# A change to a kernel

A Trainium2 kernel in raw Bass. Each change is traced through the code before it is run; then its result is given, and at the end why.

## The inputs

From the reference program:

~~~python
D_MODEL = 1024
BATCH = 1
SEQ = 512
DEPTH = 2
DEC_BATCH = 8
DEC_SEQ = 4
PAST_LEN = 4096
PAGE_SIZE = 128
D_FF = 2816
ML_HEADS = 4
ML_DK = 128
ML_DV = D_MODEL // ML_HEADS
GLA_HEADS = 4
GLA_DK = 128
GLA_DV = D_MODEL // GLA_HEADS
GLA_RANK = 16
GLA_TAU = 16.0
LRU_WIDTH = D_MODEL
LRU_BLOCKS = 8
LRU_BW = LRU_WIDTH // LRU_BLOCKS
LRU_C = 8.0
CONV_W = 4
CHUNK = 64
N_BRANCH = 3
EPS = 1e-6
ML_QK = ML_HEADS * ML_DK
GLA_QK = GLA_HEADS * GLA_DK
SPLITS = (ML_QK, ML_QK, D_MODEL, D_MODEL, 2 * ML_HEADS, GLA_QK, GLA_QK, D_MODEL, D_MODEL, GLA_RANK, LRU_WIDTH, LRU_WIDTH, N_BRANCH * D_MODEL)
D_IN = ML_QK * 2 + D_MODEL * 2 + 2 * ML_HEADS + GLA_QK * 2 + D_MODEL * 2 + GLA_RANK + LRU_WIDTH * 2 + N_BRANCH * D_MODEL
kernel_name = 'hybrid_mlstm_gla_rglru_macaron_step'
F32 = jnp.float32
~~~

The reference program's inputs, by name, type and shape:

~~~text
x_prompt: float32 [1, 512, 1024]
x_sample: float32 [8, 4, 1024]
state_mlstm_C: float32 [2, 8, 4, 256, 128]
state_mlstm_n: float32 [2, 8, 4, 128]
state_mlstm_m: float32 [2, 8, 4]
state_gla_S: float32 [2, 8, 4, 128, 256]
state_lru_h: float32 [2, 8, 1024]
state_lru_conv: float32 [2, 8, 3, 1024]
norm_ffn1: float32 [2, 1024]
w_ffn1_in: float32 [2, 1024, 5632]
w_ffn1_out: float32 [2, 2816, 1024]
norm_mix: float32 [2, 1024]
w_in: float32 [2, 1024, 11288]
b_ml_if: float32 [2, 8]
g_ml_norm: float32 [2, 1024]
w_gla_lr2: float32 [2, 16, 512]
b_gla_gate: float32 [2, 512]
g_gla_norm: float32 [2, 1024]
w_conv: float32 [2, 4, 1024]
b_conv: float32 [2, 1024]
w_lru_a: float32 [2, 8, 128, 128]
b_lru_a: float32 [2, 1024]
w_lru_i: float32 [2, 8, 128, 128]
b_lru_i: float32 [2, 1024]
lru_lambda: float32 [2, 1024]
w_out: float32 [2, 1024, 1024]
norm_ffn2: float32 [2, 1024]
w_ffn2_in: float32 [2, 1024, 5632]
w_ffn2_out: float32 [2, 2816, 1024]
norm_final: float32 [1024]
~~~

## The kernel

This version passes the check below. Parts that the changes do not touch are left out, as marked.

~~~python
from contextlib import ExitStack
import concourse.bass as bass
from concourse import mybir
F32 = mybir.dt.float32
F32R = mybir.dt.float32r
I32 = mybir.dt.int32
ALU = mybir.AluOpType
ACT = mybir.ActivationFunctionType
ds = bass.ds
P = 128
D = 1024
KT = D // P
DEPTH = 2
T = 512
SEQS, TS = 8, 4
NS = SEQS * TS
N = T + NS
HALF = N // 2
FF = 2816
HEADS = 4
DK = 128
DV = D // HEADS
C = 128
NC = T // C
# ... lines 25 to 27 left out
NL = len(LEVELS)
# ... lines 29 to 50 left out
V_CONV, V_BCONV, V_BA, V_BI, V_LAM, V_BGLA = 40, 72, 80, 88, 96, 104
V_COLS = 108
V_FIRST = DEPTH * V_COLS
V_ALL = V_FIRST + KT
# ... lines 55 to 60 left out
class Chain:
    def __init__(self, eng, sem, ready):
        self.eng, self.sem, self.ready, self.n = eng, sem, ready, 0
        self.spare = eng.alloc_register(f"{sem.name}_spare")
        eng.reg_mov(self.spare, 1)
    def hold(self):
        self.eng.reg_alu(self.spare, self.spare, 1, ALU.max)
    def end(self):
        self.eng.wait_ge(self.ready, self.spare)
    def restart(self):
        self.hold()
        self.eng.sem_clear(self.sem)
        self.n = 0
    def link(self, ins):
        self.n += 1
        ins.then_inc(self.sem, 1)
        self.eng.wait_ge(self.sem, self.n)
CONST_LOADS = 13
def trunk(nc, x_T, w_up1, w_down1, w_mix, w_gates, w_o, w_up2, w_down2, vec, b_if, w_lr2, w_ra, w_ri, consts, level_masks,
          m0, c0, n0, s0, h0, conv0, o_y, o_pc, o_pm, o_ps, o_ph, o_pconv,
          o_sc, o_sn, o_sm, o_ss, o_sh, o_sconv, rows_dram):
    with ExitStack() as ctx:
        def sb(name, shape, dt=F32, where=ctx):
            return where.enter_context(nc.sbuf_tensor(name, shape, dt))
        def sem(name):
            return ctx.enter_context(nc.semaphore(name))
# ... lines 87 to 92 left out
        V = sb("vectors", [P, V_ALL])
# ... lines 94 to 100 left out
        xg = sb("xg", [P, N])
# ... lines 102 to 112 left out
        wSs = sb("wSs", [P, NS])
        reset = sb("reset", [P, N])
# ... lines 115 to 130 left out
        qT = sb("qT", [P, N], where=heads)
        kT = sb("kT", [P, N], where=heads)
        qs = sb("qs", [P, N], where=heads)
        val = sb("val", [P, NC + 1, DV + P], where=heads)
        seven = sb("seven", [P, NL, N], where=heads)
# ... lines 136 to 143 left out
        CS = sb("CS", [P, SEQS, DV], where=heads)
# ... lines 145 to 151 left out
        lr2 = sb("lr2", [P, P], where=heads)
# ... lines 153 to 175 left out
        Q = psum("mix", [P, 4, 512])
# ... lines 177 to 199 left out
        root_done = sem("root_done")
        head_samples = sem("head_samples")
# ... lines 202 to 209 left out
        a_scores, a_kw, a_u, a_c = sem("a_scores"), sem("a_weights"), sem("a_update"), sem("a_state")
        a_den, a_out, a_h, a_us = sem("a_denominator"), sem("a_out"), sem("a_h"), sem("a_sample_update")
# ... lines 212 to 217 stand in the diff
        b_u, b_c, b_out, b_h = sem("b_update"), sem("b_state"), sem("b_out"), sem("b_h")
        b_us, b_sq, b_sqs, b_var = sem("b_sample_update"), sem("b_squares"), sem("b_square_sum"), sem("b_var")
# ... lines 220 to 227 left out
        RB, SI, EM, Ex = seven[:, 0:4, :], seven[:, 4, :], seven[:, 5, :], seven[:, 6, :]
        glr = xg[64:80, :]
        kh, bc, eb = sq, acc, sd
        rr, aa = sd, (sq, xg)
        first_sq = (sq, xg)
        def halves(ap):
            return ap.rearrange("p (a b) -> p a b", a=2)
        def banks(p):
            return p[:, :, 0:HALF]
        block = ctx.enter_context(nc.Block())
        @block.sync
        def _(sp):
            sp.dma_start(V[:], vec).then_inc(vec_loaded, 16)
# ... lines 241 to 245 left out
            def ffn(L, first, w_up, w_down, gates=False):
                n = L * LAYER_BLOCKS + first
                up = down = 0
                for half, tiles in enumerate(FF_HALVES):
                    if gates and half == 1:
                        sp.dma_start(gstage[:], w_gates[L]).then_inc(gate_loaded, 16)
                    with sp.Fori(0, tiles // 2) as i:
# ... lines 253 to 256 left out
                    with sp.Fori(0, KT // 2) as i:
# ... lines 258 to 262 left out
            with sp.Fori(0, DEPTH) as L:
                ffn(L, 0, w_up1, w_down1, gates=True)
                with sp.Fori(0, MIX_BLOCKS // 2) as i:
                    for j in range(2):
                        load(L * LAYER_BLOCKS + i * 2 + (BLK_MIX + j), j, w_mix[L, i * 2 + j])
                with sp.Fori(0, OUT_BLOCKS // 2) as i:
# ... lines 269 to 301 left out
        def _(pe):
            def three_pass(out, lhs, rhs, first, last):
                (lh, ll), (rh, rl) = lhs, rhs
                for a, b, f, z in ((lh, rh, first, False), (ll, rh, False, False), (lh, rl, False, last)):
                    mm = [pe.matmul(out(h), a(h), b(h), start=f, stop=z) for h in range(2)]
# ... lines 307 to 309 left out
            def tile(t, slot, k_tiles, width, col, act=(xh, xl), weights=(wh, wl), late=None, fresh=None,
# ... lines 311 to 315 left out
                for k in ks:
# ... lines 317 to 321 left out
                    mm = three_pass(lambda h: p[:, h, 0:HALF],
# ... lines 323 to 325 left out
                if ks[-1] == k_tiles - 1:
                    mm.then_inc(tile_done, count)
            def norm_squares():
                pe.wait_ge(const_loaded, 16 * CONST_LOADS)
                for h in range(2):
                    mm = pe.matmul(Q[:, h, 0:HALF], ones[:], acc[:, h * HALF:(h + 1) * HALF], start=True, stop=True)
# ... lines 332 to 359 left out
            def value_tiles(t, j):
                for which, starts in enumerate(([c * C for c in range(NC)], [N - C])):
                    pe.wait_ge(tile_free, t + which + 1)
                    for c, tok in enumerate(starts):
                        out = pair[which][:, c // 2, c % 2 * DV:(c % 2 + 1) * DV]
                        for k in range(KT):
                            for a, b, f, z in ((xh, wh, k == 0, False), (xl, wh, False, False),
                                               (xh, wl, False, k == KT - 1)):
                                mm = pe.matmul(out, a[:, k, tok:tok + C], b[:, j, k * DV:(k + 1) * DV],
                                               start=f, stop=z)
                    mm.then_inc(tile_done, 1)
# ... lines 371 to 381 left out
            def gate_block(L):
# ... lines 383 to 387 left out
                for c in range(NC + 1):
                    tok = c * C if c < NC else N - C
                    mm = pe.matmul(Q[:, 2, c:c + 1], acc[:, tok:tok + C], ones[:, 0:1], start=True, stop=True)
                mm.then_inc(norm_sum, 1)
            def sample_states(b_, v, out_col, lhs_of):
                for s_ in range(SEQS):
                    mm = pe.matmul(Q[:, b_, out_col + s_ * TS:out_col + (s_ + 1) * TS], lhs_of(s_, v),
                                   qs[:, T + s_ * TS:T + (s_ + 1) * TS], start=False, stop=s_ == SEQS - 1,
                                   skip_group_check=True)
                return mm
            def sample_updates(pair_, b_, done):
                for e in range(2):
                    mm = pe.matmul(Q[:, b_, e * DV:(e + 1) * DV], Kws[:, 2 * pair_ + e, :], V4[:],
                                   start=True, stop=True)
                mm.then_inc(done, 1)
            def column_sum(src, b_, done):
                for h in range(2):
                    mm = pe.matmul(Q[:, b_ + h, 0:HALF], ones[:], src[:, h * HALF:(h + 1) * HALF], start=True, stop=True)
                mm.then_inc(done, 1)
            def mlstm_head(L, i, first=False):
# ... lines 408 to 415 left out
                pe.wait_ge(root_done, L * (2 * HEADS) + i + 1)
                pe.wait_ge(head_samples, taken)
                for c in range(NC):
                    sl = slice(c * C, (c + 1) * C)
                    pe.matmul(Q[:, 0, sl], kT[:, sl], qT[:, sl], start=True, stop=True)
# ... lines 421 to 425 left out
                mm = pe.matmul(Q[0:NS, 2, 0:NS], kT[:, sm], qT[:, sm], start=True, stop=True)
                if first:
                    pe.wait_ge(a_row, L + 1)
                    for c in range(NC + 1):
                        row = merged[0:HEADS, 3, :]
                        m = C if c < NC else NS
                        mm = pe.matmul(Q[0:m, 2, 200 + c * HEADS:200 + (c + 1) * HEADS], row[:, c * C:c * C + m],
                                       ident[0:HEADS, 0:HEADS], start=True, stop=True)
                mm.then_inc(a_scores, 1)
                def updates():
                    pe.wait_ge(a_kw, B + 1)
                    for c in range(NC):
                        pe.matmul(Q[:, c, 0:DV + P], Kw[:, c, :], val[:, c, :], start=True, stop=True).then_inc(a_u, 1)
                def sample_out(v):
# ... lines 440 to 442 left out
                    pe.matmul(Q[:, 3, SM + v * NS:SM + (v + 1) * NS], val[:, NC, v * P:(v + 1) * P],
                              wSs[:], start=True, stop=False, skip_group_check=True)
                    if v < 2:
                        sample_states(3, v, SM + v * NS, lambda s_, v_: CS[:, s_, v_ * P:(v_ + 1) * P])
                pair_block(n + 2, t + 4, 0, updates,
                           ((), ((KT - 2, lambda: sample_out(0)),)))
                def over_chunks(v):
                    vs = slice(v * P, (v + 1) * P)
                    for c in range(NC):
                        sl = slice(c * C, (c + 1) * C)
                        mm = pe.matmul(Q[:, v, sl], val[:, c, vs], wS[:, sl], start=True, stop=c == 0)
                        if c:
                            mm = pe.matmul(Q[:, v, sl], Cst[:, c - 1, vs], qs[:, sl], start=False, stop=True)
                    return mm
# ... lines 457 to 459 left out
                pe.matmul(Q[:, 3, SM + 2 * NS:SM + 3 * NS], ones[:], qn[:], start=False, stop=True,
                          skip_group_check=True)
# ... lines 462 to 473 left out
                pair_block(n + 3, t + 6, 1, mean, ((), ((2, lambda: sample_updates(1, 3, a_us)), (6, third))))
                pe.wait_ge(a_sqs, B + 1)
# ... lines 476 to 491 stand in the diff
                sm = slice(T, N)
                def ring(r):
                    if r >= 4:
                        pe.wait_ge(b_took, B * 10 + (r - 3))
# ... lines 496 to 501 stand in the diff
                            sl = slice(c * C, (c + 1) * C)
                            lhs, rhs = (kT[:, sl], qT[:, sl]) if r == 0 else (seven[:, r - 1, sl], seven[:, r - 1, sl])
                            mm = pe.matmul(Q[:, q, sl], lhs, rhs, start=True, stop=True)
                        mm.then_inc(b_ring, 1)
                    q = ring(NL + 1)
                    for c in range(NC):
                        sl = slice(c * C, (c + 1) * C)
                        mm = pe.transpose(Q[:, q, sl], kh[:, sl], ident[:])
                    mm.then_inc(b_ring, 1)
                    q = ring(NL + 2)
                    pe.transpose(Q[0:NS, q, P:2 * P], kh[:, sm], ident[:])
                    pe.matmul(Q[0:NS, q, 0:NS], kT[:, sm], qT[:, sm], start=True, stop=True)
                    for e in range(NLS):
                        lv = seven[:, NL - NLS + e, sm]
                        mm = pe.matmul(Q[0:NS, q, (e + 1) * NS:(e + 2) * NS], lv, lv, start=True, stop=True)
                    mm.then_inc(b_ring, 1)
                pair_block(n + 2, t + 4, 0, scores)
                pe.wait_ge(b_took, B * 10 + 10)
                for c in range(NC):
# ... lines 521 to 531 stand in the diff
                            sl = slice(c * C, (c + 1) * C)
                            mm = pe.matmul(Q[:, v, sl], val[:, c, vs], wS[:, sl], start=True, stop=c == 0)
# ... lines 534 to 539 stand in the diff
                taken = L * (8 * HEADS) + i * 4 + (4 * HEADS + 1)
                pe.wait_ge(b_sqs, B + 1)
                sample_updates(1, 2, b_us)
# ... lines 543 to 547 left out
            def lru_pair(L, i, j2):
# ... lines 549 to 551 left out
                def gates(j):
# ... lines 553 to 556 left out
                    for w_, b_ in ((wra, 0), (wri, 2)):
                        for h in range(2):
                            mm = pe.matmul(Q[:, b_ + h, 0:HALF], w_[:, 2 * j2 + j, :], xc[:, j, h * HALF:(h + 1) * HALF],
                                           start=True, stop=True)
                    mm.then_inc(l_ri, 1)
# ... lines 562 to 566 left out
            with pe.Fori(0, DEPTH) as L:
                ffn(L, 0, 0, 0, L * (3 * KT) + KT)
                gate_block(L)
# ... lines 570 to 577 stand in the diff
                with pe.Fori(0, OUT_BLOCKS // 2) as i:
                    for j in range(2):
                        n = L * LAYER_BLOCKS + i * 2 + (BLK_OUT + j)
# ... lines 581 to 590 left out
        def _(act):
            chain = Chain(act, act_chain, init_done)
            act.dma_start(x[:, 0:KT // 2, :], x_T[:, 0:KT // 2, :]).then_inc(x_loaded[0], 16)
            act.wait_ge(init_done, 1)
            def ln_1p_exp_neg_abs(dst, src, done):
                chain.link(act.activation(dst, src, ACT.Abs))
                chain.link(act.activation(dst, dst, ACT.Exp, scale=-1.0))
                act.activation(dst, dst, ACT.Ln, bias=one_t[0:dst.shape[0], :]).then_inc(done, 1)
# ... lines 599 to 602 left out
            def high_part(m, g_col):
                act.activation(xh[:, m, :], x[:, m, :], ACT.Copy, scale=V[:, ds(g_col, 1)]).then_inc(xh_ready, 1)
            act.wait_ge(vec_loaded, 16)
            for m in range(KT):
# ... lines 607 to 611 left out
                if m in (1, 4):
                    first = m // 4
                    act.wait_ge(block_loaded[first], 16)
                    act.activation(wh[:, first, :], stage[:, first, :], ACT.Copy).then_inc(hi_done, 1)
            def decay_rates():
                for l in range(DEPTH):
                    ln_1p_exp_neg_abs(c8[:, l * KT:(l + 1) * KT],
                                      V[:, l * V_COLS + V_LAM:l * V_COLS + V_LAM + KT], c8_in)
            def norm_root(k, tokens_too=False):
# ... lines 621 to 623 left out
                act.activation(halves(sd[:]), banks(Q[:, 0:2]), ACT.Sqrt, bias=eps_t[:],
# ... lines 625 to 631 left out
            def ffn(L, first, first_tile, norm, g_col, gates=False, last=False):
                nh = L * (LAYER_BLOCKS // 2) + first // 2
                t = L * LAYER_TILES + first_tile
                norm_root(norm)
                for half, tiles in enumerate(FF_HALVES):
# ... lines 637 to 658 left out
                    with act.Fori(0, KT // 2 - 1) as i:
                        down(i, tiles * P)
                    down(KT // 2 - 1, 0 if last and half == 1 else 2 * D)
# ... lines 662 to 670 left out
            def head_root():
                act.activation(halves(hsq[:, 1, :]), banks(Q[:, 0:2]), ACT.Sqrt, bias=eps_t[:],
                               scale=1.0 / DV).then_inc(root_done, 1)
            def load_rows(i):
                act.dma_start(RB[:, 0:3, :].rearrange("p a b -> p (a b)"),
                              spread(rows_dram[ds(i, 1), 0:3 * N], 0, P)).then_inc(a_rows, 16)
            def mlstm_head(L, i, first=False, last=False):
# ... lines 678 to 685 left out
                act.dma_start(CS[:], c0[L, i]).then_inc(a_cs, 16)
                act.dma_start(nS[:, 0, :], n0[L, i]).then_inc(a_cs, 16)
                if first:
                    split_hi(nh + 1, 0, t + 1, 2 * D)
                act.wait_ge(a_exin, B + 1)
                for c in range(NC):
                    sl = slice(c * C, (c + 1) * C)
                    act.activation(Ex[:, sl], Ex[:, sl], ACT.Exp, bias=cols[:, ds(i + c * HEADS, 1)])
                act.activation(Ex[0:NS, T:N], Ex[0:NS, T:N], ACT.Exp,
                               bias=cols[0:NS, ds(i + NC * HEADS, 1)]).then_inc(a_ex, 1)
                if not first:
                    split_hi(nh + 1, 0, t + 1, 2 * D)
                if not last:
# ... lines 699 to 711 left out
                act.wait_ge(a_var, B + 1)
                head_root()
# ... lines 714 to 729 stand in the diff
                act.wait_ge(b_diff, B + 1)
                inv = 1.0 / 16.0
                act.activation(seven[:, 0:NL - NLS, 0:T], seven[:, 0:NL - NLS, 0:T], ACT.Exp, scale=inv)
                act.activation(seven[:, NL - NLS:NL, :], seven[:, NL - NLS:NL, :], ACT.Exp, scale=inv)
                act.activation(eb[:], bc[:], ACT.Exp, scale=inv)
                act.activation(kh[:], kh[:], ACT.Exp, scale=inv).then_inc(b_exp, 1)
                split_hi(nh + 1, 1, t + 3, 2 * D)
                gates = gate_tiles(t + 4)
                next(gates)
                split_hi(nh + 2, 0, t + 5, 2 * D)
                act.wait_ge(b_c, B * NC + NC)
                act.dma_start(o_ps[L, i], Cst[:, NC - 1, 0:DV]).then_inc(state_stored, 16)
# ... lines 742 to 747 stand in the diff
                head_root()
                act.wait_ge(head_samples, L * (8 * HEADS) + i * 4 + (4 * HEADS + 5))
                act.dma_start(o_ss[L, i], CS[:]).then_inc(state_stored, 16)
            def lru_pair(L, i, j2):
# ... lines 752 to 754 left out
                def gates(j):
                    k = pr * 2 + j
                    g = L * V_COLS + i * 4 + (2 * j2 + j)
# ... lines 758 to 760 left out
                    act.activation(halves(rr[:]), banks(Q[:, 0:2]), ACT.Sigmoid, bias=V[:, ds(g + V_BA, 1)])
                    act.activation(halves(ii[:, j]), banks(Q[:, 2:4]), ACT.Sigmoid,
                                   bias=V[:, ds(g + V_BI, 1)]).then_inc(l_sig, 1)
                    act.wait_ge(l_sig, k + 2)
                    c = L * KT + i * 4 + (2 * j2 + j)
                    act.activation(aa[j][:], rr[:], ACT.Exp, scale=c8[:, ds(c, 1)])
                    act.activation(tt[:, j], rr[:], ACT.Tanh, scale=nc8[:, ds(c, 1)]).then_inc(l_at, 1)
# ... lines 768 to 784 left out
            def mix(L):
                norm_root(L * 3 + 1, tokens_too=True)
                chain.restart()
                act.wait_ge(gate_in, L + 1)
                ln_1p_exp_neg_abs(merged[0:HEADS, 6, :], merged[0:HEADS, 5, :], gate_ln)
# ... lines 790 to 794 left out
                act.dma_start(lr2[64:80, :], w_lr2[L, 0]).then_inc(b_lr, 16)
                load_rows(0)
                mlstm_head(L, 0, first=True)
# ... lines 798 to 806 stand in the diff
                act.dma_start(cv0[:], conv0[L]).then_inc(l_vec, 16)
                for i in range(KT // 4):
# ... lines 809 to 815 left out
                with act.Fori(0, OUT_BLOCKS // 2) as i:
                    for j in range(2):
                        t = L * LAYER_TILES + i * 4 + (TILE_OUT + 2 * j)
                        for e in range(2):
                            squares(t + e, i * 4 + 2 * j + e, L * V_COLS + i * 4 + (V_FFN2 + 2 * j + e))
                        split_hi(L * (LAYER_BLOCKS // 2) + i + (BLK_OUT // 2 + 1), j, t + 1, 2 * D)
            for L in range(DEPTH):
                ffn(L, 0, 0, L * 3, L * V_COLS + V_MIX, gates=True)
                mix(L)
                ffn(L, BLK_FFN2, TILE_FFN2, L * 3 + 2, L * V_COLS + V_NEXT, last=L == DEPTH - 1)
            chain.end()
            norm_root(3 * DEPTH)
        @block.vector
        def _(dve):
            chain = Chain(dve, dve_chain, init_done)
            link = chain.link
            tt_, ts_, stt = dve.tensor_tensor, dve.tensor_scalar, dve.scalar_tensor_tensor
            rs2 = halves(rstd[:])
            def tile_ready(t):
                dve.wait_ge(tile_done, t + 3)
            def take(t, slot, dst, scale=None):
                tile_ready(t)
                if scale is None:
                    ins = tt_(halves(dst), banks(pair[slot]), rs2, ALU.mult)
                else:
                    ins = stt(halves(dst), banks(pair[slot]), scale, rs2, ALU.mult, ALU.mult)
                ins.then_inc(tile_free, 1)
                dve.wait_ge(tile_free, t + 3)
            def split_lo(n, slot, width):
                dve.wait_ge(hi_done, n + 1)
                tt_(wl[:, slot, 0:width], stage[:, slot, 0:width], wh[:, slot, 0:width].bitcast(F32),
                    ALU.subtract).then_inc(split_done, 1)
            def prepare(m, g_col, n_sq, squares=sq):
                dve.wait_ge(xh_ready, n_sq + 1)
                stt(xl[:, m, :], x[:, m, :], V[:, ds(g_col, 1)], xh[:, m, :].bitcast(F32), ALU.mult, ALU.subtract)
                dve.wait_ge(sq_ready, n_sq + 1)
                tt_(acc[:], acc[:], squares[:], ALU.add).then_inc(acc_ready, 1)
                dve.wait_ge(acc_ready, n_sq + 1)
            def residual(t, slot, m, scale):
                tile_ready(t)
                stt(halves(x[:, m, :]), banks(pair[slot]), scale, halves(x[:, m, :]),
                    ALU.mult, ALU.add).then_inc(tile_free, 1)
                dve.wait_ge(tile_free, t + 3)
            def clear_acc():
                chain.restart()
                link(dve.memset(acc[:], 0.0))
            def reciprocal_norm(k):
                dve.wait_ge(sd_ready, k + 1)
                chain.restart()
                link(dve.reciprocal(rstd[:], sd[:]))
            def ffn(L, first, first_tile, h_base, norm, g_col, gates=False, last=False):
# ... lines 867 to 870 left out
                for half, tiles in enumerate(FF_HALVES):
                    def up(i, width):
                        chain.restart()
                        for j in range(2):
# ... lines 875 to 881 left out
                            tt_(hl[:, i * 2 + j, :], hp[:], hi.bitcast(F32), ALU.subtract).then_inc(h_done, 1)
# ... lines 883 to 890 left out
                    if gates and half == 1:
                        dve.wait_ge(gate_hi, L + 1)
                        tt_(gwl, gstage[:], gwh.bitcast(F32), ALU.subtract).then_inc(gate_split, 1)
# ... lines 894 to 909 left out
            dve.memset(t8[:], 0.0).then_inc(root_done, 1)
            dve.wait_ge(root_done, 1)
# ... lines 912 to 923 left out
            def decay_rates():
                dve.wait_ge(c8_in, DEPTH)
                for l in range(DEPTH):
                    s_ = slice(l * KT, (l + 1) * KT)
# ... lines 928 to 932 left out
            def gate_rows(L):
# ... lines 934 to 938 left out
                tt_(halves(glr), g[64:80], rs2[64:80], ALU.mult).then_inc(tile_free, 1)
                link(ts_(R[4], R[4], bif[:, ds(L, 1), 0], None, ALU.add))
                ts_(R[5], R[5], bif[:, ds(L, 1), 1], None, ALU.add).then_inc(gate_in, 1)
# ... lines 942 to 944 left out
                tt_(R[3], R[4], R[5], ALU.subtract).then_inc(a_row, 1)
# ... lines 946 to 974 left out
            def take_sample_values(t):
                tile_ready(t)
                v_ = val[0:NS, NC, 0:DV]
                ts_(v_, pair[1][C - NS:C, 0, 0:DV], rstdT[C - NS:C, NC:NC + 1], None, ALU.mult).then_inc(tile_free, 1)
# ... lines 979 to 1009 left out
            def sample_states(decay, pair_, b_, updated, B, number):
                dve.wait_ge(updated, B * 4 + (pair_ + 1))
                for e in range(2):
                    s_ = 2 * pair_ + e
                    k = T + s_ * TS + TS - 1
                    ins = stt(CS[:, s_, :], CS[:, s_, :], decay[:, k:k + 1], Q[:, b_, e * DV:(e + 1) * DV],
                              ALU.mult, ALU.add)
                ins.then_inc(head_samples, 1)
                dve.wait_ge(head_samples, number * 4 + (pair_ + 2))
            def square_sum(squared, k, done):
                dve.wait_ge(squared, k + 1)
                tt_(hsq[:, 0, :], hsq[:, 0, :], hsq[:, 1, :], ALU.add).then_inc(done, 1)
                dve.wait_ge(done, k + 1)
            def merge_head(i, first, number, done=None):
                dve.wait_ge(root_done, number + 2)
# ... lines 1025 to 1036 left out
            def mlstm_head(L, i, first=False):
# ... lines 1038 to 1050 left out
                link(tt_(Ex[:, 0:T].rearrange("p (c t) -> p c t", c=NC),
                         RB[:, 0, 0:T].rearrange("p (c t) -> p c t", c=NC),
                         spread(neg_p[:].unsqueeze(1), 1, NC), ALU.add))
                ins = tt_(Ex[0:NS, T:N], RB[0:NS, 0, T:N], neg_s[:], ALU.add)
                if first:
# ... lines 1056 to 1060 left out
                link(tt_(qs[:], qT[:], SI, ALU.mult))
                if not first:
# ... lines 1063 to 1068 left out
                link(tt_(wSs[0:NS], Ex[0:NS, T:N], Q[0:NS, 2, 0:NS], ALU.mult))
                link(dve.tensor_reduce(w1[0:NS], Ex[0:NS, T + TS - 1:N:TS], mybir.AxisListType.X, ALU.add))
                link(ts_(Kf[0:NS], Q[0:NS, 2, NS:NS + P], w1[0:NS], None, ALU.mult))
# ... lines 1072 to 1083 left out
                if not first:
# ... lines 1085 to 1088 left out
                for sl, den in ((slice(0, T), Q[:, 2, :]), (slice(T, N), Q[:, 3, SM + 2 * NS:SM + 3 * NS])):
                    link(stt(tg[:, sl], den, -1.0, EM[:, sl], ALU.mult, ALU.max))
# ... lines 1091 to 1095 left out
                link(tt_(nS[:, 1, :], nS[:, 1, :], Q[:, 3, SM + 3 * NS:SM + 3 * NS + SEQS], ALU.add))
                dve.wait_ge(a_out, B + 1)
                link(tt_(Hh[:, :, 0:T], Q[:, 0:2, :], spread(tg[:, 0:T].unsqueeze(1), 1, 2), ALU.mult))
                tt_(wS[:], Hh[:, 0, :], Hh[:, 1, :], ALU.add).then_inc(a_h, 1)
                take_gate(L, i, t + 6, 0, 0, acts + 2, "branch", gcol)
                dve.wait_ge(a_mean, B + 1)
                for v in range(2):
                    ins = stt(halves(Hh[:, v, :]), banks(Q[:, 0:2]), -1.0 / DV, halves(Hh[:, v, :]), ALU.mult, ALU.add)
                ins.then_inc(a_hc, 1)
                sample_states(SI, 0, 2, a_us, B, number)
                sample_states(SI, 1, 3, a_us, B, number)
                square_sum(a_sq, B, a_sqs)
                take_gate(L, i, t + 7, 1, 1, acts + 3, "branch", gcol + 1)
                link(tt_(Hh[:], Hh[:], Gm[:], ALU.mult))
# ... lines 1110 to 1116 stand in the diff
                t = L * LAYER_TILES + i * HEAD_TILES + (TILE_MIX + GATE_TILES + HEADS * HEAD_TILES)
# ... lines 1118 to 1131 stand in the diff
                    bv = bc[:, 0:m_].rearrange("p (n a h) -> p n a h", a=2, h=h_)
                    ev = seven[:, l, 0:m_].rearrange("p (n a h) -> p n a h", a=2, h=h_)
                    mid = spread(bv[:, :, 0, h_ - 1:h_], 2, h_)
                    tt_(ev[:, :, 1, :], bv[:, :, 1, :], mid, ALU.subtract)
                    ins = tt_(ev[:, :, 0, :], mid, bv[:, :, 0, :], ALU.subtract)
                link(ins)
                bp = bc[:, 0:T].rearrange("p (c t) -> p c t", c=NC)
                bs = bc[:, T:N].rearrange("p (c t) -> p c t", c=SEQS)
# ... lines 1140 to 1145 stand in the diff
                for l in range(NL):
                    if l == NL // 2:
# ... lines 1148 to 1150 left out
                    ev = seven[:, l, 0:m_].rearrange("p (n a h) -> p n a h", a=2, h=h_)
                    for a, src in ((1, qT), (0, kT)):
                        sv = src[:, 0:m_].rearrange("p (n a h) -> p n a h", a=2, h=h_)
                        tt_(ev[:, :, a, :], ev[:, :, a, :], sv[:, :, a, :], ALU.mult)
                tt_(qs[:], qT[:], eb[:], ALU.mult)
# ... lines 1156 to 1162 left out
                def level(r):
# ... lines 1164 to 1168 left out
                    else:
                        chain.hold()
# ... lines 1171 to 1178 left out
                As = wSs[0:NS]
# ... lines 1180 to 1183 left out
                dve.wait_ge(b_took, B * 10 + 10)
                take_gate(L, i, t + 5, 1, 1, acts + 1, "silu", None)
# ... lines 1186 to 1197 stand in the diff
                take_gate(L, i, t + 7, 1, 1, acts + 3, "branch", gcol + 1,
                          between=lambda: (sample_states(eb, 1, 2, b_us, B, number),
                                           sample_states(eb, 2, 3, b_us, B, number)))
# ... lines 1201 to 1206 stand in the diff
                t = L * LAYER_TILES + i * 12 + (TILE_MIX + GATE_TILES + 2 * HEADS * HEAD_TILES + 6 * j2)
                chain.restart()
                def at(j):
                    return i * 4 + (2 * j2 + j)
                def take_x(j):
                    tile_ready(t + j)
                    tt_(lxp[:, j, 3:3 + HALF], pair[j][:, 0, 0:HALF], rstd[:, 0:HALF], ALU.mult)
                    tt_(lxp[:, j, 3 + HALF:3 + T], pair[j][:, 1, 0:T - HALF], rstd[:, HALF:T], ALU.mult)
                    tt_(lxs[:, j, :, 3:3 + TS],
                        pair[j][:, 1, T - HALF:HALF].rearrange("p (s t) -> p s t", t=TS),
# ... lines 1217 to 1220 left out
                def conv(j):
                    col = L * V_COLS + i * 4 + (2 * j2 + j)
                    xs = xc[:, j, T:N].rearrange("p (s t) -> p s t", t=TS)
                    w = [V[:, ds(col + (V_CONV + KT * a), 1)] for a in range(4)]
                    b = V[:, ds(col + V_BCONV, 1)]
                    ts_(xc[:, j, 0:T], lxp[:, j, 0:T], w[0], b, ALU.mult, ALU.add)
                    link(ts_(xs, lxs[:, j, :, 0:TS], w[0], b, ALU.mult, ALU.add))
                    for a in range(1, 4):
                        stt(xc[:, j, 0:T], lxp[:, j, a:a + T], w[a], xc[:, j, 0:T], ALU.mult, ALU.add)
                        ins = stt(xs, lxs[:, j, :, a:a + TS], w[a], xs, ALU.mult, ALU.add)
# ... lines 1231 to 1235 left out
                def recur(j):
# ... lines 1237 to 1239 left out
                    stt(tt[:, j], hseq[:, j, :], 1.0, tt[:, j], ALU.add, ALU.mult).then_inc(l_min, 1)
# ... lines 1241 to 1246 left out
                    link(tt_(ii[:, j, starts], ii[:, j, starts], t8[:], ALU.add))
                    link(dve.memset(aa[j][:, starts], 0.0))
                    link(dve.tensor_tensor_scan(hseq[:, j, :], aa[j][:], ii[:, j], 0.0, ALU.mult, ALU.add))
                    dve.tensor_copy(ph[:, ds(at(j), 1)], hseq[:, j, T - 1:T])
                    link(dve.tensor_copy(sh[:, at(j), :], hseq[:, j, T + TS - 1:N:TS]))
                def take_y(v):
                    take(t + 2 + v, v, lyg[:, v, :])
# ... lines 1254 to 1268 left out
                take(t + 4, 0, tt[:, 0])
                recur(1)
                take(t + 5, 1, tt[:, 1])
                split(4)
                def merge(v):
# ... lines 1274 to 1276 left out
                    link(tt_(tt[:, v], tt[:, v], merged[:, at(v), :], ALU.add))
                    link(dve.tensor_copy(mh[:, at(v), :], tt[:, v]))
                    tt_(ml[:, at(v), :], tt[:, v], mh[:, at(v), :].bitcast(F32), ALU.subtract).then_inc(m_ready, 1)
                    dve.wait_ge(m_ready, pr * 2 + (v + 1))
                return merge
            def mix(L):
# ... lines 1283 to 1288 left out
                chain.restart()
                link(dve.memset(val[:, :, DV:DV + P], 1.0))
                link(dve.memset(val[:, NC, 0:DV], 0.0))
                link(dve.memset(Kf[:], 0.0))
                mlstm_head(L, 0, first=True)
                chain.hold()
                with dve.Fori(1, HEADS) as i:
# ... lines 1296 to 1303 stand in the diff
                link(dve.memset(lxp[:, :, 0:3], 0.0))
                merge = None
# ... lines 1306 to 1313 left out
                with dve.Fori(0, OUT_BLOCKS // 2) as i:
                    chain.restart()
                    for j in range(2):
                        for e in range(2):
                            m = i * 4 + (2 * j + e)
                            residual(L * LAYER_TILES + TILE_OUT + m, e, m, 1.0)
                            prepare(m, L * V_COLS + V_FFN2 + m, L * (3 * KT) + 2 * KT + m)
                        split_lo(L * LAYER_BLOCKS + i * 2 + (BLK_OUT + 2 + j), j, 2 * D)
                dve.wait_ge(state_stored, L * (16 * STORES) + 16 * STORES)
            for L in range(DEPTH):
                ffn(L, 0, 0, 0, L * 3, L * V_COLS + V_MIX, gates=True)
                mix(L)
                ffn(L, BLK_FFN2, TILE_FFN2, sum(FF_HALVES), L * 3 + 2, L * V_COLS + V_NEXT, last=L == DEPTH - 1)
            reciprocal_norm(3 * DEPTH)
            chain.end()
            for m in range(KT):
                g = (DEPTH - 1) * V_COLS + V_NEXT + m
                stt(x[:, m, :], x[:, m, :], V[:, g:g + 1], rstd[:], ALU.mult, ALU.mult).then_inc(y_ready, 1)
def _layout(inputs):
# ... lines 1333 to 1341 left out
    def down(w):
        w = w.reshape(DEPTH, FF // P, P, KT, P).transpose(0, 3, 2, 1, 4)
        b = np.zeros((DEPTH, 2 * KT, P, FF_HALVES[0] * P), f)
        first = 0
        for h, n in enumerate(FF_HALVES):
            b[:, h * KT:(h + 1) * KT, :, 0:n * P] = w[:, :, :, first:first + n].reshape(DEPTH, KT, P, n * P)
            first += n
# ... lines 1349 to 1354 left out
    qk, g8, r16 = HEADS * DK, 2 * HEADS, a["w_gla_lr2"].shape[1]
# ... lines 1356 to 1358 left out
    for q, k, v, o, br in ((mq, mk, mv, mo, 0), (gq, gk, gv, gg, 1)):
        for h in range(HEADS):
            c1, c2 = slice(h * DK, (h + 1) * DK), slice(h * DV, (h + 1) * DV)
# ... lines 1362 to 1436 left out
~~~

## The check

Each version is built for the chip and then run in the instruction-level simulator with its race detector on. The run must end, and the outputs must be finite and agree with the reference within bounds. A version can fail by a data race, a semaphore race, a deadlock, NaN or inf, wrong values, a read of memory that it has not written, or a refusal by the build. The simulator fills memory that was never written with NaN and refuses most reads of bytes that still belong to an earlier tile.

## Change 1, to the kernel above

~~~diff
--- before.py
+++ after.py
@@ -212,6 +212,7 @@
         a_mean, a_hc, a_sq, a_sqs = sem("a_mean"), sem("a_centred"), sem("a_squares"), sem("a_square_sum")
         a_var = sem("a_var")
         a_row, a_keys, b_keys = sem("a_exponent_row"), sem("a_sample_keys"), sem("b_sample_keys")
+        b_outs = sem("b_sample_out")
         b_lr, b_cs = sem("b_lr_loaded"), sem("b_state_loaded")
         b_z, b_zin, b_ln, b_diff, b_exp = sem("b_z"), sem("b_z_in"), sem("b_ln"), sem("b_diff"), sem("b_exp")
         b_fac, b_ring, b_took = sem("b_factors"), sem("b_ring_full"), sem("b_ring_took")
@@ -476,16 +477,19 @@
                 column_sum(hsq[:, 0], 0, a_var)
                 pe.wait_ge(head_samples, taken + 2)
                 sample_updates(3, 3, a_us)
-            def gla_head(L, i):
+            def decays(B, b_):
+                pe.wait_ge(b_lr, B * 16 + 16)
+                for h in range(2):
+                    mm = pe.matmul(Q[:, b_ + h, 0:HALF], lr2[64:80, :], xg[64:80, h * HALF:(h + 1) * HALF],
+                                   start=True, stop=True)
+                mm.then_inc(b_z, 1)
+            def gla_head(L, i, first=False, last=False):
                 B = L * HEADS + i
                 n = L * LAYER_BLOCKS + i * HEAD_BLOCKS + (BLK_MIX + HEADS * HEAD_BLOCKS)
                 t = L * LAYER_TILES + i * HEAD_TILES + (TILE_MIX + GATE_TILES + HEADS * HEAD_TILES)
-                pe.wait_ge(b_lr, B * 16 + 16)
-                pe.wait_ge(root_done, L * (2 * HEADS) + HEADS + 1 + i)
-                for h in range(2):
-                    mm = pe.matmul(Q[:, h, 0:HALF], lr2[64:80, :], xg[64:80, h * HALF:(h + 1) * HALF],
-                                   start=True, stop=True)
-                mm.then_inc(b_z, 1)
+                if first:
+                    pe.wait_ge(root_done, L * (2 * HEADS) + HEADS + 1 + i)
+                    decays(B, 2)
                 pair_block(n, t, 0)
                 block_ready(n + 1)
                 value_tiles(t + 2, 1)
@@ -496,6 +500,7 @@
                     return r % 4
                 def scores():
                     pe.wait_ge(b_fac, B + 1)
+                    pe.wait_ge(root_done, L * (2 * HEADS) + HEADS + 1 + i)
                     for r in range(NL + 1):
                         q = ring(r)
                         for c in range(NC):
@@ -521,11 +526,8 @@
                     pe.matmul(Q[:, c, 0:DV], Kw[:, c, :], val[:, c, 0:DV], start=True, stop=True).then_inc(b_u, 1)
                 def outputs():
                     pe.wait_ge(b_c, B * NC + NC)
-                    pe.wait_ge(b_cs, B * 16 + 16)
-                    for v in range(2):
-                        pe.matmul(Q[:, 2, v * NS:(v + 1) * NS], val[:, NC, v * P:(v + 1) * P], wSs[:],
-                                  start=True, stop=False, skip_group_check=True)
-                        sample_states(2, v, v * NS, lambda s_, v_: CS[:, s_, v_ * P:(v_ + 1) * P])
+                    if not last:
+                        decays(B + 1, 2)
                     for v in range(2):
                         vs = slice(v * P, (v + 1) * P)
                         for c in range(NC):
@@ -534,6 +536,14 @@
                             if c:
                                 mm = pe.matmul(Q[:, v, sl], Cst[:, c - 1, vs], qs[:, sl], start=False, stop=True)
                     mm.then_inc(b_out, 1)
+                    pe.wait_ge(b_cs, B * 16 + 16)
+                    if not last:
+                        pe.wait_ge(b_zin, B + 2)
+                    for v in range(2):
+                        pe.matmul(Q[:, 2, v * NS:(v + 1) * NS], val[:, NC, v * P:(v + 1) * P], wSs[:],
+                                  start=True, stop=False, skip_group_check=True)
+                        mm = sample_states(2, v, v * NS, lambda s_, v_: CS[:, s_, v_ * P:(v_ + 1) * P])
+                    mm.then_inc(b_outs, 1)
                     pe.wait_ge(b_keys, B + 1)
                     sample_updates(0, 3, b_us)
                 pair_block(n + 3, t + 6, 1, outputs)
@@ -570,8 +580,10 @@
                 mlstm_head(L, 0, first=True)
                 with pe.Fori(1, HEADS) as i:
                     mlstm_head(L, i)
-                with pe.Fori(0, HEADS) as i:
+                gla_head(L, 0, first=True)
+                with pe.Fori(1, HEADS - 1) as i:
                     gla_head(L, i)
+                gla_head(L, HEADS - 1, last=True)
                 with pe.Fori(0, KT // 4) as i:
                     lru_pair(L, i, 0)
                     lru_pair(L, i, 1)
@@ -714,16 +726,20 @@
                 act.wait_ge(head_samples, L * (8 * HEADS) + i * 4 + 5)
                 act.dma_start(o_sc[L, i], CS[:]).then_inc(state_stored, 16)
                 act.dma_start(o_sn[L, i], nS[:, 1, :]).then_inc(state_stored, 16)
-            def gla_head(L, i, last=False):
+            def log_decays(L, i):
+                B = L * HEADS + i
+                act.wait_ge(b_zin, B + 1)
+                if i + 1 < HEADS:
+                    act.dma_start(lr2[64:80, :], w_lr2[L, i + 1]).then_inc(b_lr, 16)
+                chain.restart()
+                ln_1p_exp_neg_abs(seven[:, 1, :], seven[:, 0, :], b_ln)
+            def gla_head(L, i):
                 B = L * HEADS + i
                 nh = L * (LAYER_BLOCKS // 2) + i * (HEAD_BLOCKS // 2) + (BLK_MIX + HEADS * HEAD_BLOCKS) // 2
                 t = L * LAYER_TILES + i * HEAD_TILES + (TILE_MIX + GATE_TILES + HEADS * HEAD_TILES)
                 stored = L * (16 * STORES) + i * 32 + (32 + 48 * HEADS)
-                chain.restart()
-                act.wait_ge(b_zin, B + 1)
-                if not last:
-                    act.dma_start(lr2[64:80, :], w_lr2[L, i + 1]).then_inc(b_lr, 16)
-                ln_1p_exp_neg_abs(seven[:, 1, :], seven[:, 0, :], b_ln)
+                if i == 0:
+                    log_decays(L, i)
                 act.wait_ge(state_stored, stored)
                 act.dma_start(CS[:], s0[L, i]).then_inc(b_cs, 16)
                 split_hi(nh + 1, 0, t + 1, 2 * D)
@@ -742,6 +758,8 @@
                 next(gates)
                 act.wait_ge(b_h, B + 1)
                 act.activation(hsq[:], Hh[:], ACT.Square).then_inc(b_sq, 1)
+                if i + 1 < HEADS:
+                    log_decays(L, i + 1)
                 next(gates, None)
                 split_hi(nh + 2, 1, t + 7, 2 * D)
                 act.wait_ge(b_var, B + 1)
@@ -798,9 +816,8 @@
                 with act.Fori(1, HEADS - 1) as i:
                     mlstm_head(L, i)
                 mlstm_head(L, HEADS - 1, last=True)
-                with act.Fori(0, HEADS - 1) as i:
+                for i in range(HEADS):
                     gla_head(L, i)
-                gla_head(L, HEADS - 1, last=True)
                 act.wait_ge(heads_done, L + 1)
                 act.wait_ge(state_stored, L * (16 * STORES) + 16 * (STORES - 4))
                 act.dma_start(h0t[:], h0[L]).then_inc(l_vec, 16)
@@ -1110,7 +1127,16 @@
                 split_lo(n + 5, 1, 2 * D)
                 sample_states(SI, 2, 2, a_us, B, number)
                 sample_states(SI, 3, 3, a_us, B, number)
-            def gla_head(L, i, first=False):
+            def take_decays(L, i):
+                z = seven[:, 0, :]
+                dve.wait_ge(b_z, L * HEADS + i + 1)
+                ts_(halves(z), banks(Q[:, 2:4]), V[:, ds(L * V_COLS + i + V_BGLA, 1)], None, ALU.add).then_inc(b_zin, 1)
+            def sum_decays(L, i):
+                z, l_, la = seven[:, 0, :], seven[:, 1, :], seven[:, 2, :]
+                dve.wait_ge(b_ln, L * HEADS + i + 1)
+                link(stt(la, z, 0.0, l_, ALU.min, ALU.subtract))
+                link(dve.tensor_tensor_scan(bc[:], reset[:], la, 0.0, ALU.mult, ALU.add))
+            def gla_head(L, i, first=False, last=False):
                 B = L * HEADS + i
                 number = L * (2 * HEADS) + i + HEADS
                 n = L * LAYER_BLOCKS + i * HEAD_BLOCKS + (BLK_MIX + HEADS * HEAD_BLOCKS)
@@ -1118,14 +1144,10 @@
                 acts = L * (8 * HEADS) + i * 4 + 4 * HEADS
                 gcol = L * V_COLS + i * 2 + V_GGLA
                 chain.restart()
-                dve.wait_ge(b_z, B + 1)
-                z, l_, la = seven[:, 0, :], seven[:, 1, :], seven[:, 2, :]
-                ts_(halves(z), banks(Q[:, 0:2]), V[:, ds(L * V_COLS + i + V_BGLA, 1)], None,
-                    ALU.add).then_inc(b_zin, 1)
-                take(t, 0, qT[:], DK ** -0.5)
-                dve.wait_ge(b_ln, B + 1)
-                link(stt(la, z, 0.0, l_, ALU.min, ALU.subtract))
-                link(dve.tensor_tensor_scan(bc[:], reset[:], la, 0.0, ALU.mult, ALU.add))
+                if first:
+                    take_decays(L, i)
+                    take(t, 0, qT[:], DK ** -0.5)
+                    sum_decays(L, i)
                 for l in range(NL):
                     h_ = LEVELS[l]
                     m_ = N if l >= NL - NLS else T
@@ -1140,6 +1162,8 @@
                 tt_(kh[:, 0:T].rearrange("p (c t) -> p c t", c=NC), spread(bp[:, :, C - 1:C], 2, C), bp, ALU.subtract)
                 tt_(kh[:, T:N].rearrange("p (c t) -> p c t", c=SEQS), spread(bs[:, :, TS - 1:TS], 2, TS), bs,
                     ALU.subtract).then_inc(b_diff, 1)
+                if not first:
+                    take(t, 0, qT[:], DK ** -0.5)
                 take(t + 1, 1, kT[:])
                 split_lo(n + 2, 0, 2 * D)
                 dve.wait_ge(b_exp, B + 1)
@@ -1186,12 +1210,15 @@
                 split_lo(n + 4, 0, 2 * D)
                 for c in range(NC):
                     states(c, DV, lambda c_: eb[:, c_ * C + C - 1:(c_ + 1) * C], lambda c_: c_, b_u, b_c, B * NC)
+                if not last:
+                    take_decays(L, i + 1)
                 masked_keys(Kf[0:NS]).then_inc(b_keys, 1)
                 dve.wait_ge(b_keys, B + 1)
                 merge_head(HEADS - 1 if first else i - 1, first, number - 1)
                 take_gate(L, i, t + 6, 0, 0, acts + 2, "branch", gcol)
                 dve.wait_ge(b_out, B + 1)
                 dve.tensor_copy(Hh[:, :, 0:T], Q[:, 0:2, :])
+                dve.wait_ge(b_outs, B + 1)
                 dve.tensor_copy(Hh[:, :, T:N], Q[:, 2, 0:2 * NS].rearrange("p (v t) -> p v t", v=2)).then_inc(b_h, 1)
                 sample_states(eb, 0, 3, b_us, B, number)
                 square_sum(b_sq, B, b_sqs)
@@ -1201,6 +1228,8 @@
                 split_lo(n + 5, 1, 2 * D)
                 sample_states(eb, 3, 2, b_us, B, number)
                 link(tt_(Hh[:], Hh[:], Gm[:], ALU.mult))
+                if not last:
+                    sum_decays(L, i + 1)
             def lru_pair(L, i, j2, before):
                 pr = L * (KT // 2) + i * 2 + j2
                 n = L * LAYER_BLOCKS + i * (2 * LRU_BLOCKS) + (BLK_MIX + 2 * HEADS * HEAD_BLOCKS + LRU_BLOCKS * j2)
@@ -1296,8 +1325,10 @@
                     mlstm_head(L, i)
                 gla_head(L, 0, first=True)
                 chain.hold()
-                with dve.Fori(1, HEADS) as i:
+                with dve.Fori(1, HEADS - 1) as i:
                     gla_head(L, i)
+                chain.hold()
+                gla_head(L, HEADS - 1, last=True)
                 chain.restart()
                 merge_head(HEADS - 1, False, L * (2 * HEADS) + (2 * HEADS - 1), heads_done)
                 dve.wait_ge(heads_done, L + 1)
~~~

### Trace

1. The diff, hunk by hunk.
 - Semaphore list: adds `b_outs`.
 - PE, after `mlstm_head`: new helper `decays(B, b_)`, which reads `lr2` and `xg[64:80]`, writes Q banks `b_` and `b_+1`, and increments `b_z`. In `gla_head` it runs with `b_=2` only if `first`; the old code wrote banks 0 and 1 for every head.
 - PE `scores`: gains the `root_done` wait.
 - PE `outputs`: `decays(B + 1, 2)` comes after the `b_c` wait. The sample matmuls in bank 2 move behind `b_out` and a `b_zin` wait, and end in `b_outs`.
 - PE loop: head 0 and the last head are peeled.
 - ACT: `log_decays` is split out, called at head 0 and after the Square of each earlier head. The loop is unrolled.
 - DVE: `take_decays` reads banks 2:4 and writes `seven[:, 0]`. `sum_decays` writes `seven[:, 2]` and `bc`. Both are called one head ahead, `take(t, 0, qT)` moves behind `b_diff` for later heads, and the loop is peeled.

2. Counts of `b_lr` and `b_z`. `lr2` is loaded once in `mix` and again in `log_decays(L, i)` when `i + 1 < HEADS`, so there are four loads per layer. In layer 0, head 0 waits 16. The `decays(1, 2)` in head 0 waits 32, supplied by `log_decays(L, 0)`. The last call, `decays(3, 2)`, is in head 2 and waits 64, supplied by `log_decays(L, 2)`, which ran inside head 1 on ACT. The last head makes no call. `b_z` and `b_zin` reach 4 per layer. The counts close. The reload of `lr2` follows `b_zin`, which follows `b_z`, so the PE read is over first.

3. Does the new wait `pe.wait_ge(b_zin, B + 2)` close a cycle? DVE gives it in `take_decays(L, i + 1)`, right after the four `states` calls and before `masked_keys`. It needs `b_z` at B+2, which PE gives straight after `b_c` at `B * NC + NC`. PE has not yet asked for `b_keys` there. For i=0, B=0: `b_c`=4, `b_z`=2, `b_zin`=2, then the sample matmuls, then `b_outs`=1. For the last head both sides skip. There is no cycle here.

4. Are banks 2 and 3 free for `decays(B + 1, 2)` within a GLA head? Before it stands `pe.wait_ge(b_c, B * NC + NC)`, given by `states` for c=0..3, which consumes `Q[:, c, 0:DV]`. The body of `states` is left out; its calls take `b_u` and give `b_c`, and the old sample matmuls overwrote bank 2 behind the same wait. The sample matmuls then reuse bank 2 after `b_zin`, so DVE has read it. With `start=True` the first of them clears the bank's bits; the second `start=True` comes after the first group has ended, so no open sum is lost. DVE copies `Q[:, 2, 0:2 * NS]` after `b_outs`, and `sample_updates(1, 2, b_us)` waits for `b_sqs`, which follows `b_h`. Steady state closes.

5. `seven` written a head early. `take_decays` overwrites `seven[:, 0]`, which PE reads at ring 1. DVE stands behind `b_took` at `B * 10 + 10` on its own queue, and ring fills were announced through `b_ring`. ACT writes `seven[:, 1]` after `b_zin`. `sum_decays` waits `b_ln` and links both its instructions, so `bc` is complete before the next head's level loop reads it. ACT's earlier read of `bc` for `eb` ended with `b_exp`. `qT` is taken after `b_diff` but before the factor loop that reads it, and tiles t and t+1 keep their order. These close.

6. The ACT chain: `log_decays` calls `chain.restart()`. Every earlier `link` on ACT was waited for at once, so the clear has no pending increment of that chain behind it. On DVE, `chain.hold()` stands in front of the peeled last head, and `gla_head` itself begins with `chain.restart()`. No fault is visible.

7. Now the peeled first call. Are banks 2 and 3 free when head 0 runs `decays(B, 2)`? The PE tail of `mlstm_head` is:
 `column_sum(hsq[:, 0], 0, a_var)`
 `pe.wait_ge(head_samples, taken + 2)`
 `sample_updates(3, 3, a_us)`.
 Then `gla_head(L, 0, first=True)` runs `pe.wait_ge(root_done, L * (2 * HEADS) + HEADS + 1 + i)` and `decays(B, 2)`, whose only own wait is `b_lr`. The `for h in range(2)` matmuls write bank 2 and bank 3, columns 0 to 271, with `start=True`.

8. Who still needs those banks? The mLSTM head's DVE tail ends with `sample_states(SI, 2, 2, a_us, B, number)` and `sample_states(SI, 3, 3, a_us, B, number)`. The first reads `Q[:, 2, e * DV:(e + 1) * DV]`, the second the same columns of bank 3. The last one waits `a_us` at `B * 4 + 4`, given by the PE's final `sample_updates(3, 3, a_us)`. That is the PE work immediately in front of the decays.

9. Does `root_done` order those reads? For layer 0 the wait is 5: one increment from `dve.memset(t8[:], 0.0)` and four from the mLSTM `head_root` calls. ACT runs `act.wait_ge(a_var, B + 1)` and `head_root()`; only afterwards comes `act.wait_ge(head_samples, ... + 5)`. So the fourth root needs only the column sum, which PE issued before `sample_updates(3, 3, a_us)`. It says nothing about pairs 2 and 3 on DVE.

10. Does `head_samples` at `taken + 2` order them? It covers two pairs of the head. DVE takes pairs 0 and 1 first, then `square_sum`, a gate, and later pairs 2 and 3. The line setting `taken` for this head is left out, but the wait stands before PE issues pair 3's update, so it cannot cover DVE's read of that update without stopping both engines.

11. Does `b_lr` order them? The load for head 0 is issued in `mix` before `mlstm_head(L, 0)` on ACT, so it is met long before. The old code avoided this: the decay product went to banks 0 and 1, which the root frees, and banks 2 and 3 were first touched in `scores` behind `b_fac`, which DVE gives after its own sample reads. The move to banks 2 and 3 dropped that cover for the first head.

12. The consequence: PE queues `sample_updates(3, 3)` and then the decay matmuls with no wait between that covers DVE's reads for pairs 2 and 3. DVE is released by `a_us` to read bank 3 while PE overwrites it; bank 2 is likewise open for pair 2. The Trainium skill's PSUM page says a TensorE write and a VectorE read in one bank and quadrant must be kept apart by a semaphore, that the hardware does not arbitrate, and that the collision gives wrong data.

13. Weighing. The unordered overwrite of bank 3 exists on every schedule, at the first passage from mLSTM to GLA in layer 0, before any GLA result. A wrong CS state would follow from the same place but be met later than the race report. The remaining new accesses close on `b_c`, `b_zin`, `b_outs` and `b_ln`. The forecast is a data race on PSUM banks 2 and 3 between `decays(B, 2)` and the last mLSTM head's `sample_states`.

Verdict before the run: it fails with a data race (chance of passing: 5 in 100).

### Result

The version failed with a data race.

~~~text
PsumBankConflict: PSUM bank conflict (core 0): PE WRITE(mix) and the earlier DVE READ(mix) both use PSUM bank 6, partitions 0-31, and nothing orders them: the earlier instruction is DVE instruction #482 and engine PE is only synchronized with DVE instructions through #477.
Prior Instruction I-9609 : DVE TensorScalarPtr out=[dt.float32@CS_set+1280:[[2048, 128], [1, 256]]] in=[dt.float32@CS_set+1280:[[2048, 128], [1, 256]], dt.float32@seven_set+2711:[[3808, 128], [1, 1]], dt.float32@mix_set+1280:[[2048, 128], [1, 256]]] op0=AluOpType.mult reverse0=False op1=AluOpType.add reverse1=False apply_transpose=False is_tensor_scalar_addr=False is_scalar_tensor_tensor=True is_tensor_tensor_scan=False negate_second_output=False  update:S[head_samples]++1
Current Instruction I-2820 :  PE Matmult wait:S[b_lr_loaded]>=R[PE_tmp_2817] out=[dt.float32@mix_set+1024:[[2048, 128], [1, 272]]] in=[dt.float32@xg_set+34816:[[544, 16], [1, 272]], dt.float32@lr2_set+8192:[[128, 16], [1, 128]]] start_tensor_calc=True stop_tensor_calc=True tile_size=(32, 128) tile_position=(64, 0) 
~~~

## Trying a fix

Steps 7 to 12 found this fault. DVE #482 is `sample_states(SI, 2, 2, ...)` with e = 1, reading `mix_set+1280`. The PE write at `mix_set+1024` is `decays(B, 2)`, bank 2, h = 0. PE knows DVE only through #477. It needs `head_samples` at `L * (8 * HEADS) + (4 * HEADS + 1)`, which also frees bank 3.

~~~diff
--- before.py
+++ after.py
@@ -490,4 +490,5 @@
                 if first:
                     pe.wait_ge(root_done, L * (2 * HEADS) + HEADS + 1 + i)
+                    pe.wait_ge(head_samples, L * (8 * HEADS) + (4 * HEADS + 1))
                     decays(B, 2)
                 pair_block(n, t, 0)
~~~

`sample_states` awaits `number * 4 + (pair_ + 2)`; with number 3 and pair 3 that is 17, the new count in layer 0, and 49 in layer 1. It follows both bank reads. PE has already given the last `a_us`, so DVE can reach 17 without the decays. Later heads stay covered by `b_c` and `b_zin`. The risk left is a second fault in the early decay pipeline, hidden in `merge_head` or other left-out lines; the printed counts close, so a pass is likelier. Chance of passing: 82 in 100.

The patched version passed the check.

The run confirms that a wait for pair 3's DVE update orders both banks; the patched version was not run on a chip. The value 3 of `number` is set in a left-out line, but ACT's printed wait for `head_samples` at `L * (8 * HEADS) + i * 4 + 5` gives the same 17 for i = 3 in layer 0. The patch cures the fault and keeps every move of the change. It gives up an overlap: at head 0, PE now holds the decays and `pair_block(n, t, 0)` behind the last mLSTM sample updates on DVE. Whether the `root_done` wait in front of it is still needed was not tested alone.

## Why change 1 failed

The deciding rule is on the Trainium skill's PSUM page: a TensorE write and a VectorE read of one bank and quadrant need a semaphore between them. Before the change, head 0's product went to banks 0 and 1, freed by `root_done`; banks 2 and 3 were next written in `scores`, behind `b_fac`. On trn2 the results could be wrong: the page says that such a collision is not arbitrated and that the colliding reader mostly gets wrong data, and a late read could find overwritten updates.

The trace in hindsight. Steps 7 to 12 decided it. Step 13 puts bank 3 in front, while the message names bank 2 and pair 2, which step 12 gave as "likewise open". Whether bank 3 alone would be reported was not run. Step 10 rested on the left-out line that sets `taken`, step 4 on the left-out body of `states`, and step 11 on the left-out line that gives `b_fac`. The patched version keeps `decays(B, 2)`, `decays(B + 1, 2)`, `b_outs` and the early `take_decays`, so the check accepts what steps 3 to 6 closed; that settles nothing for the chip.

To carry over. When a matmul result moves to other PSUM banks, list the last reads and writes by other engines in the new banks, in the quadrants that the matmul writes, for every place it is issued, the peeled first call included. Then check that what TensorE has waited for by then covers each of them.
